# A change to a kernel

A Trainium2 kernel in raw Bass. Each change is traced through the code before it is run; then its result is given, and at the end why.

## The inputs

From the reference program:

~~~python
D_MODEL = 1024
BATCH = 1
SEQ = 256
DEPTH = 1
CHUNK = 64
N_MEM = 256
HEAD_DIM = 64
D_MIX = D_MODEL
FOX_HEADS = D_MIX // 2 // HEAD_DIM
CHK_HEADS = D_MIX // 2 // HEAD_DIM
D_FOX = FOX_HEADS * HEAD_DIM
D_CHK = CHK_HEADS * HEAD_DIM
LEFT_CHUNKS = 8
BAND = (LEFT_CHUNKS + 1) * CHUNK
MAX_REL = 128
N_REL = 2 * MAX_REL + 1
Q_BLOCK = 128
MEM_HEADS = 4
MEM_HEAD_DIM = D_MODEL // MEM_HEADS
D_FF = 4 * D_MODEL
EPS = 1e-6
D_IN = 3 * D_FOX + FOX_HEADS + 3 * D_CHK
GDN_HEAD_K = 128
GDN_HEAD_V = 128
GDN_HEADS = D_MODEL // GDN_HEAD_V
GDN_CONV = 4
GDN_CHUNK = 64
GDN_QK_DIM = GDN_HEADS * GDN_HEAD_K
GDN_V_DIM = GDN_HEADS * GDN_HEAD_V
GDN_CONV_DIM = 2 * GDN_QK_DIM + GDN_V_DIM
ATT_HEAD_DIM = 128
ATT_HEADS = D_MODEL // ATT_HEAD_DIM
ATT_KV_HEADS = 2
ATT_Q_DIM = ATT_HEADS * ATT_HEAD_DIM
ATT_KV_DIM = ATT_KV_HEADS * ATT_HEAD_DIM
IDX_HEADS = 8
IDX_DIM = 64
TOPK_MAX = 256
ROPE_THETA = 500000.0
ROPE_FRACTION = 4
D_FF_2 = 4 * D_MODEL
_drawn_inputs = setup_inputs
def setup_inputs(seed=0):
    out = dict(first_inputs(seed))
    for name, value in second_inputs(seed + 1).items():
        if name != "x":
            out[name + "_2"] = value
    return out
def setup_inputs(seed=0):
    import zlib
    import numpy as np
    out = dict(_drawn_inputs(seed))
    spreads = {}
    factors = {'norm_mix_g_2': 6.238,
     'gdn_norm_g_2': 8.0,
     'q_norm_g_2': 23.12,
     'k_norm_g_2': 22.991,
     'norm_mlp_g_2': 15.334}
    for name, (base, spread) in spreads.items():
        noise = np.random.default_rng([zlib.crc32(name.encode()), seed]).standard_normal(out[name].shape)
        drawn = base * np.exp(spread * noise) if base else spread * noise
        out[name] = __import__('jax').numpy.asarray(drawn.astype(out[name].dtype))
    for name, factor in factors.items():
        out[name] = (out[name] * factor).astype(out[name].dtype)
    return out
~~~

## The kernel

This version passes the check below. Parts that the changes do not touch are left out, as marked.

~~~python
from contextlib import ExitStack
import numpy as np
import concourse.bass as bass
from concourse import mybir
F32 = mybir.dt.float32
F32R = mybir.dt.float32r
ALU = mybir.AluOpType
ACT = mybir.ActivationFunctionType
AX_X = mybir.AxisListType.X
P = 128
S = 256
NT = S // P
D = 1024
KC = D // P
# ... lines 15 to 22 left out
GH, GD = 8, 128
# ... lines 24 to 28 left out
RAW_SLOTS = 4
SPLIT_SLOTS = 3
AHEAD = SPLIT_SLOTS - 1
C_ID, C_CAUSAL, C_ZERO, C_SEL, C_DMASK = 0, 128, 384, 640, 648
C_LEVEL = C_DMASK + P
LEVELS = 7
BLOCK, FIRST = 16, 4
# ... lines 36 to 39 left out
N_CONST = C_ISIN + NT * IR
# ... lines 41 to 82 left out
    units, of = [], {}
# ... lines 84 to 97 left out
        of[tag] = of.get(tag, []) + ids
# ... lines 99 to 139 left out
class Count:
    def __init__(self):
        self.seen = {}
    def wait(self, eng, sem, k=1):
        key = (id(eng), id(sem))
        self.seen[key] = self.seen.get(key, 0) + k
        eng.wait_ge(sem, self.seen[key])
def build_program(nc, w, consts, small, rel, out):
    units, of = weight_units(w)
    NU = len(units)
    ctx = ExitStack()
    with ctx:
        def sb(name, shape, dt=F32, at=ctx):
            return at.enter_context(nc.sbuf_tensor("s_" + name, shape, dt))
        def sem(name):
            return ctx.enter_context(nc.semaphore(name))
# ... lines 156 to 160 left out
        h_hi = sb("h_hi", [P, KC, S], F32R)
        h_lo = sb("h_lo", [P, KC, S], F32R)
        x = sb("x", [P, NT, D])
        xn = sb("xn", [P, NT, D])
        cst = sb("cst", [P, N_CONST])
# ... lines 166 to 171 left out
        gpost = sb("gpost", [P, D])
# ... lines 173 to 184 left out
        junk = sb("junk", [P, 512])
# ... lines 186 to 241 left out
        b0.close()
        b1 = ExitStack()
        khat = sb("khat", [P, NT, GH, GD], at=b1)
        kb = sb("kb", [P, NT, GH, GD], at=b1)
        qh = sb("qh", [P, NT, GH, GD], at=b1)
        vb = sb("vb", [P, NT, GH, GD], at=b1)
        kdec = sb("kdec", [P, GH, GD], at=b1)
# ... lines 249 to 257 stand in the diff
        cin = sb("cin", [P, 2, 3 + S], at=c1)
# ... lines 259 to 267 stand in the diff
        S1 = sb("S1", [P, GH, GD], at=b3)
        b3.close()
        a0.close()
        a1 = ExitStack()
        khT = sb("khT", [P, NT, GH, P], at=a1)
        kbqT = sb("kbqT", [P, NT, 2, GH, P], at=a1)
        a1.close()
        a2 = ExitStack()
        Tm = sb("Tm", [P, 2, 4, P], at=a2)
        Um = [sb("Um0", [P, 2, 4, P], at=a2), Um1]
        Bt = sb("Bt", [P, 2, 4, P], at=a2)
        Yb = sb("Yb", [P, 2, 4, P], at=a2)
        a2.close()
        acc = [ctx.enter_context(nc.psum_tensor(f"acc{i}", [P, 512], F32)) for i in range(4)]
        aux = [ctx.enter_context(nc.psum_tensor(f"aux{i}", [P, 512], F32)) for i in range(4)]
        w_loaded = [sem(f"w_loaded{i}") for i in range(RAW_SLOTS)]
        w_hi_done, w_lo_done, unit_done = sem("w_hi_done"), sem("w_lo_done"), sem("unit_done")
        tile_done = sem("tile_done")
        acc_free = [sem(f"acc_free{i}") for i in range(4)]
        x_in, id_in, gain_in, mem_in, cst_in, small_in, rel_in, gpost_in = [sem(n) for n in (
            "x_in", "id_in", "gain_in", "mem_in", "cst_in", "small_in", "rel_in", "gpost_in")]
        ss_done, rstd_done, diag_done, nt_tr, nt_hi, nt_lo = [sem(n) for n in (
            "ss_done", "rstd_done", "diag_done", "nt_tr", "nt_hi", "nt_lo")]
        ws_hi_done, ws_lo_done, ws_mm, narrow_copied, narrow_done = [sem(n) for n in (
            "ws_hi_done", "ws_lo_done", "ws_mm", "narrow_copied", "narrow_done")]
        set_done, rel_done = sem("set_done"), sem("rel_done")
        fb_mm, fb_done = sem("fb_mm"), sem("fb_done")
        gate_v, gate_a, gate_tr, gate_ct, sel_done = [sem(n) for n in ("gate_v", "gate_a", "gate_tr", "gate_ct", "sel_done")]
        sc_done, l_done, p_done, pt_done, ptc_done, pv_done, rinv_done, y_done = [sem(n) for n in (
            "sc_done", "l_done", "p_done", "pt_done", "ptc_done", "pv_done", "rinv_done", "y_done")]
        r2_done = sem("r2_done")
        x_done, relu_done, hid_tr, hid_hi_done, hid_lo_done = [sem(n) for n in (
            "x_done", "relu_done", "hid_tr", "hid_hi_done", "hid_lo_done")]
        mq_tr, mq_copied = sem("mq_tr"), sem("mq_copied")
        stored = sem("stored")
        g2_in, g2_a, g2_g, g2_tr, g2_ct, g2_sel, g2_tm, g2_eg = [sem("g2_" + n) for n in ("in", "a", "g", "tr", "ct", "sel", "tm", "eg")]
        set2_done, ik_done, rope_i, iqT_mm, iqT_copied = [sem(n) for n in (
            "set2_done", "ik_done", "rope_i", "iqT_mm", "iqT_copied")]
        idx_mm, idx_relu, idx_acc, aqk_ss, aqk_rms, aqk_scaled, aqk_done, aT_mm, aT_copied = [sem(n) for n in (
            "idx_mm", "idx_relu", "idx_acc", "aqk_ss", "aqk_rms", "aqk_scaled", "aqk_done", "aT_mm", "aT_copied")]
        conv_done, conv2_done, tanh_done, qkv_done = [sem(n) for n in ("conv_done", "conv2_done", "tanh_done", "qkv_done")]
        gate_tanh, tok_mm, tok_copied, tok_sq, tok_ss, tok_rms, tok_done = [sem(n) for n in (
# ... lines 310 to 316 stand in the diff
        r_mm, r_copied, x_mm, x_scaled, rhs_done, qs_mm, qs_done, v_mm, v_copied, o_mm, o_done, o_ss, o_rms, merged_done = [
            sem("out_" + n) for n in ("r_mm", "r_copied", "x_mm", "x_scaled", "rhs", "qs_mm", "qs_done", "v_mm", "v_copied",
                                      "o_mm", "o_done", "o_ss", "o_rms", "merged")]
        def ident():
            return cst[:, C_ID:C_ID + P]
# ... lines 322 to 351 left out
        def unit_mm(pe, u, hi, lo, fresh=None, parts=range(4)):
            def chunk_ready(k):
                if fresh is not None:
                    pe.wait_ge(nt_lo, fresh + k + 1)
# ... lines 356 to 390 left out
        def pair_mm(pe, u, hi, lo, fresh=None, before_t=None, within=None):
# ... lines 392 to 396 left out
            for t in range(NT):
# ... lines 398 to 400 left out
                for v in (u, u + 1):
                    r = units[v]
                    wh, wl = w_hi[v % SPLIT_SLOTS], w_lo[v % RAW_SLOTS]
                    for kk in range(4):
# ... lines 405 to 409 left out
                        if fresh is not None:
                            pe.wait_ge(nt_lo, fresh + KC * t + k + 1)
# ... lines 412 to 422 left out
        def tile_mm(pe, u, t, hi, lo, fresh=None, parts=range(4)):
            r = units[u]
            o, ts = acc[r["banks"][t]][:], slice(t * P, (t + 1) * P)
            wh, wl = w_hi[u % SPLIT_SLOTS], w_lo[u % RAW_SLOTS]
            for kk in parts:
                k, cs = r["k0"] + kk, slice(kk * 512, (kk + 1) * 512)
                if t == 0:
                    pe.wait_ge(w_lo_done, 4 * u + kk + 1)
                if fresh is not None:
                    pe.wait_ge(nt_lo, fresh + KC * t + k + 1)
                pe.matmul(o, hi[:, k, ts], wh[:, cs], start=r["first"] and kk == 0, stop=False)
                pe.matmul(o, hi[:, k, ts], wl[:, cs], start=False, stop=False)
                i = pe.matmul(o, lo[:, k, ts], wh[:, cs], start=False, stop=r["last"] and kk == 3)
            return i
        def four(bank):
            return bank[:].rearrange("p (h s) -> p h s", h=4)
        def quad_pe(pe, bank, src, t, g):
            for c in range(4):
                k = 4 * g + c
                i = pe.transpose(bank[:, c * P:(c + 1) * P], src[:, t, k * P:(k + 1) * P], ident())
            i.then_inc(nt_tr, 1)
        def quad_act(act, bank, t, g):
            N.wait(act, nt_tr)
            act.activation(h_hi[:, 4 * g:4 * g + 4, t * P:(t + 1) * P], four(bank), ACT.Copy).then_inc(nt_hi, 4)
        def quad_dve(dve, bank, t, g):
            N.wait(dve, nt_hi, 4)
            hs = (slice(None), slice(4 * g, 4 * g + 4), slice(t * P, (t + 1) * P))
            dve.tensor_tensor(h_lo[hs], four(bank), h_hi[hs].bitcast(F32), ALU.subtract).then_inc(nt_lo, 4)
# ... lines 451 to 458 left out
        def gain_dve(dve, n, t, g):
            N.wait(dve, nt_hi, 4)
            for c in range(4):
                k, ts = 4 * g + c, slice(t * P, (t + 1) * P)
                dve.scalar_tensor_tensor(h_lo[:, k, ts], tile_bank(t, g)[:, c * P:(c + 1) * P], gcol[:, GAIN[n], k:k + 1],
                                         h_hi[:, k, ts].bitcast(F32), ALU.mult, ALU.subtract).then_inc(nt_lo, 1)
# ... lines 465 to 490 left out
        def square(act, n, g, t, piece):
# ... lines 492 to 496 left out
            act.activation(junk[:], piece, ACT.Square, scale=s, accum_out=stat[:, c:c + 1]).then_inc(ss_done, 1)
# ... lines 498 to 527 left out
        def nt_dve_scale(dve, n, src, dst):
            for t in range(NT):
                N.wait(dve, rstd_done)
                c = 4 * NCOL[n] + t
                dve.tensor_scalar(dst[:, t, :], src[:, t, :], rstd[:, c:c + 1], None, ALU.mult).then_inc(diag_done, 1)
# ... lines 533 to 597 left out
        def y_dve(dve, t, g):
            N.wait(dve, nt_hi, 4)
            for c in range(4):
                k, ts = 4 * g + c, slice(t * P, (t + 1) * P)
                dve.scalar_tensor_tensor(h_lo[:, k, ts], Y_BANK[t][g][:, c * P:(c + 1) * P], gcol[:, GAIN["y"], k:k + 1],
                                         h_hi[:, k, ts].bitcast(F32), ALU.mult, ALU.subtract).then_inc(nt_lo, 1)
        def evac_b(act, u, dst, scale=1.0):
            act.wait_ge(unit_done, u + 1)
            act.activation(dst, acc[units[u]["banks"][0]][:], ACT.Copy, scale=scale).then_inc(acc_free[units[u]["banks"][0]], 1)
# ... lines 607 to 622 left out
        def at_dve_mask(dve, i, it):
            dve.wait_ge(sc_done, i + 1)
            if i >= 2:
                dve.wait_ge(p_done, i - 1)
# ... lines 627 to 636 left out
        def at_act_exp(act, i, it):
# ... lines 638 to 641 left out
            act.activation(bufs(i)[1][:, i % 3, 0:nk], bufs(i)[0][:, i % 2, 0:nk], ACT.Exp, bias=nmax[:, i:i + 1], scale=it.get("row", -1.0),
                           accum_out=rsum[:, i:i + 1]).then_inc(p_done, 1)
# ... lines 644 to 923 left out
        EVAC_B = {"fq": (fqT, 0.125), "fk": (fkT, 1.0), "cq": (cqT, 0.125), "ck": (ckT, 1.0), "mk": (mkT, 1.0), "mq": (mqT, 0.0625)}
# ... lines 925 to 934 left out
        def evacuate(act, tag, j):
            u = of[tag][j]
            if tag in EVAC_B:
                dst, scale = EVAC_B[tag]
# ... lines 939 to 1006 left out
        def both(ap, n=NT):
            return ap.unsqueeze(1).broadcast_to([ap.shape[0], n] + list(ap.shape[1:]))
# ... lines 1009 to 1022 left out
        def gates2_dve(dve):
# ... lines 1024 to 1027 left out
            dve.scalar_tensor_tensor(g16[2], g16[1], -1.0, both(A_EXP), ALU.mult, ALU.mult).then_inc(g2_g, 1)
# ... lines 1029 to 1041 left out
        def gates2_pool(pool):
            pool.wait_ge(g2_ct, 2)
            pool.tensor_tensor(sel_l[0:40], both(sel_a[0:40, :], 8),
                               cst[0:40, C_SEL:C_SEL + 8].unsqueeze(2).broadcast_to([40, 8, S]), ALU.mult).then_inc(g2_sel, 1)
# ... lines 1046 to 1053 left out
        def rope(dve, v, t, parts):
            n = parts[0][2][0].shape[-1]
            heads = parts[-1][1]
# ... lines 1057 to 1071 left out
        def ik_act(act):
            act.wait_ge(narrow_done, 2)
            act.wait_ge(g2_in, 1)
            for t in range(NT):
                c = t * 88 + 16
                act.activation(iqk[:, t, IH:IH + 2, :], both(aux[1][:, c:c + ID]), ACT.Copy).then_inc(ik_done, 1)
# ... lines 1078 to 1197 left out
        def aqk_act(act):
            for j in range(5):
                act.wait_ge(aT_mm, j + 1)
                dst = aqT[:, 2 * j:2 * j + 2, :] if j < 4 else akT[:, 0:2, :]
                act.activation(dst, aux[j % 4][:], ACT.Copy, scale=hcol[:, j // 4:j // 4 + 1]).then_inc(aT_copied, 1)
        def qkv_act_in(act, j):
# ... lines 1204 to 1212 left out
            for tap in (3, 2, 1, 0):
                dst = qkvT[:, c, :] if tap == 3 else cprod[:, j % 2, tap, :]
                i = act.activation(dst, acc[b][:, S:2 * S], ACT.Copy, scale=conv_h[:, c, tap:tap + 1])
            i.then_inc(acc_free[b], 1)
        def conv_pool(pool, j):
            wait_read(pool, of["qkv"][j])
            c = 2 * j + 1
            for tap in (2, 1, 0):
                d = 3 - tap
                if d > 1:
                    pool.drain()
                i = pool.tensor_tensor(qkvT[:, c, d:S], qkvT[:, c, d:S], cprod[:, j % 2, tap, 0:S - d], ALU.add)
            i.then_inc(conv_done, 1)
        def conv_dve(dve, j):
            wait_read(dve, of["qkv"][j])
            c = 2 * j
            for tap in range(4):
                tw, src, dst = conv_h[:, c, tap:tap + 1], cin[:, j % 2, tap:tap + S], qkvT[:, c, :]
# ... lines 1231 to 1236 left out
        def qkv_act_tanh(act, j):
            act.wait_ge(conv_done, j + 1)
            act.wait_ge(conv2_done, j + 1)
            if j >= 2:
                act.wait_ge(qkv_done, j - 1)
            act.activation(tanh_c[:, j % 2, :], qkvT[:, 2 * j:2 * j + 2, :].rearrange("p m s -> p (m s)"), ACT.Tanh).then_inc(tanh_done, 1)
        def qkv_dve(dve, j):
            dve.wait_ge(tanh_done, j + 1)
            v = qkvT[:, 2 * j:2 * j + 2, :].rearrange("p m s -> p (m s)")
            dve.scalar_tensor_tensor(v, tanh_c[:, j % 2, :], 1.0, v, ALU.add, ALU.mult).then_inc(qkv_done, 1)
# ... lines 1247 to 1256 left out
        def gate_dve(dve, tag, j):
# ... lines 1258 to 1261 left out
            for t in range(NT):
# ... lines 1263 to 1267 left out
                elif tag == "ga":
                    i = dve.scalar_tensor_tensor(zg[:, t, cs], th, 1.0, zg[:, t, cs], ALU.add, ALU.mult)
                else:
                    i = dve.scalar_tensor_tensor(xn[:, t, cs], th, 1.0, xn[:, t, cs], ALU.add, ALU.mult)
                i.then_inc(acc_free[b], 1)
        def gate_norm_dve(dve, t):
            v = zg[:, t, :].rearrange("p (h d) -> p h d", d=GD)
            dve.tensor_tensor(v, v, both(gq4[:], GH), ALU.mult)
        TOK = [(kind, n, g) for kind in (0, 1, 2) for n in range(NT) for g in range(2)]
        squares = kdec[:].rearrange("p (j h) d -> p j (h d)", j=2)
# ... lines 1278 to 1283 stand in the diff
                i = pe.transpose(aux[b % 4][:, hh * P:(hh + 1) * P], qkvT[:, kind * 8 + 4 * g + hh, n * P:(n + 1) * P], ident())
            i.then_inc(tok_mm, 1)
        def tok_act(act, b):
            kind, n, g = TOK[b]
            act.wait_ge(tok_mm, b + 1)
            if kind < 2:
# ... lines 1290 to 1292 left out
            dst = {1: khat, 0: qh, 2: vb}[kind][:, n, 4 * g:4 * g + 4, :]
            act.activation(dst, aux[b % 4][:].rearrange("p (h d) -> p h d", h=4), ACT.Copy).then_inc(tok_copied, 1)
        def tok_dve(dve, b):
            kind, n, g = TOK[b]
            if kind < 2:
                dve.wait_ge(tok_sq, b + 1)
                c = 20 + (0 if kind == 1 else 16) + 8 * n + 4 * g
                dve.tensor_reduce(hsum[:, c:c + 4], squares[:, b % 2, :].rearrange("p (h d) -> p h d", d=GD), AX_X, ALU.add).then_inc(tok_ss, 1)
        def tok_rms_pool(pool, kind):
            pool.wait_ge(tok_ss, 4 + 4 * kind)
# ... lines 1303 to 1311 left out
        def tok_scale_dve(dve, k):
            n = k % 2
            if k == 0:
                dve.wait_ge(tok_rms, 2)
                dve.wait_ge(tok_copied, 8)
                dve.wait_ge(g2_eg, 1)
            if k < 2:
                dve.tensor_tensor(khat[:, n], khat[:, n], per_head(hrms[:, 20 + 8 * n:28 + 8 * n]), ALU.mult).then_inc(tok_done, 1)
            elif k < 4:
                dve.wait_ge(tok_done, n + 1)
                dve.tensor_tensor(kb[:, n], khat[:, n], per_head(BETA[:, n, :]), ALU.mult).then_inc(tok_done, 1)
            elif k < 6:
                dve.tensor_tensor(qh[:, n], qh[:, n], per_head(hrms[:, 36 + 8 * n:44 + 8 * n]), ALU.mult).then_inc(tok_done, 1)
            else:
                dve.wait_ge(tok_copied, 12)
                dve.tensor_tensor(vb[:, n], vb[:, n], per_head(BETA[:, n, :]), ALU.mult).then_inc(tok_done, 1)
        BACK = [(kind, n, g) for kind in range(3) for n in range(NT) for g in range(2)]
        def back_pe(pe, b):
            kind, n, g = BACK[b]
            pe.wait_ge(tok_done, 2 * kind + n + 1)
            if b < 4:
# ... lines 1333 to 1338 stand in the diff
            i.then_inc(back_mm, 1)
        def back_act(act, b):
            kind, n, g = BACK[b]
            act.wait_ge(back_mm, b + 1)
            dst = khT[:, n, 4 * g:4 * g + 4, :] if kind == 0 else kbqT[:, n, kind - 1, 4 * g:4 * g + 4, :]
# ... lines 1344 to 1351 stand in the diff
                i = pe.matmul(aux[b][:, hh * P:(hh + 1) * P], sel_l[0:40, 4 * g + hh, ts], sel_r[0:40, ts], start=True, stop=True)
            i.then_inc(dt_mm, 1)
        def dt_dve(dve, b):
            n, g = b // 2, b % 2
            dve.wait_ge(dt_mm, b + 1)
            dve.tensor_tensor(DT[:, n, 4 * g:4 * g + 4, :], aux[b][:].rearrange("p (h s) -> p h s", h=4),
                              both(cst[:, C_DMASK:C_DMASK + P], 4), ALU.add).then_inc(dt_add, 1)
        def dt_act(act, b):
            n, g = b // 2, b % 2
            act.wait_ge(dt_add, b + 1)
            v = DT[:, n, 4 * g:4 * g + 4, :]
            act.activation(v, v, ACT.Exp).then_inc(dt_done, 1)
        def kdec_dve(dve):
# ... lines 1365 to 1387 stand in the diff
        T_BANK = (aux[2], acc[FREE[0]])
        U_BANK = (aux[3], acc[FREE[1]])
        R_BANK = tuple(acc[(b + 2) % 4] for b in FREE)
        NLEV = LEVELS - FIRST
        def bt_event(n, l, g):
            return 2 * (NLEV * n + l - FIRST) + g + 1
        t_event = bt_event
        def y_event(n, l, g):
# ... lines 1396 to 1431 stand in the diff
                m, n = i + 1, BLOCK - 1 - i
                t = blk_t[:, 0:m * n].rearrange("p (c j) -> p c j", j=n)
                dve.drain()
                dve.tensor_tensor(t, blk_u[:, 0:m, i:i + 1].broadcast_to([P, m, n]), blk_a[:, i:i + 1, m:].broadcast_to([P, m, n]), ALU.mult)
                dve.drain()
                e = dve.tensor_tensor(blk_u[:, 0:m, m:], blk_u[:, 0:m, m:], t, ALU.subtract)
            e.then_inc(blk_done, 1)
        def inv_pool(pool, n):
# ... lines 1440 to 1454 stand in the diff
        def inv_tr_pe(pe, n, l, g):
            pe.wait_ge(t_done, t_event(n, l - 1, g))
            for hh in range(4):
                i = pe.transpose(U_BANK[g][:, hh * P:(hh + 1) * P], Tm[:, g, hh, :], ident())
            i.then_inc(ut_mm, 1)
        def inv_pe(pe, n, between):
            for l in range(FIRST, LEVELS):
                for g in range(2):
                    pe.wait_ge(bt_done, bt_event(n, l, g))
                    if l == FIRST:
# ... lines 1465 to 1484 left out
        def inv_act_u(act, n, l, g):
            act.wait_ge(ut_mm, u_event(n, l, g))
            act.activation(Um[n][:, g], four(U_BANK[g]), ACT.Copy).then_inc(u_copied, 1)
        def inv_act(act, n, after):
            for l in range(FIRST - 1, LEVELS):
                for g in range(2):
                    act.wait_ge(y_mm, y_event(n, l, g))
                    dst = Tm if l < FIRST else Yb
                    act.activation(dst[:, g], four(aux[g]), ACT.Copy).then_inc(y_copied, 1)
# ... lines 1494 to 1496 left out
        def inv_dve(dve, n, after):
            for l in range(FIRST, LEVELS):
                for g in range(2):
                    dve.wait_ge(ty_mm, t_event(n, l, g))
                    dve.tensor_tensor(Tm[:, g], Tm[:, g], four(T_BANK[g]), ALU.subtract).then_inc(t_done, 1)
                after(l)
        def heads(pe, bank, g, f):
            for hh in range(4):
                a, b = f(4 * g + hh, hh)
                i = pe.matmul(bank[:, hh * P:(hh + 1) * P], a, b, start=True, stop=True)
            return i
        def res_pe(pe, k):
            for g in range(2):
                if k == 0:
                    pe.wait_ge(u_copied, u_event(0, LEVELS, g))
# ... lines 1512 to 1518 stand in the diff
                    heads(pe, R_BANK[g], g, lambda h, hh: (kdec[:, h, :], vnew[:, h, :])).then_inc(r_mm, 1)
                if k == 3:
                    pe.wait_ge(r_copied, 4 + g + 1)
                    heads(pe, R_BANK[g], g, lambda h, hh: (kbqT[:, 1, 0, h, :], S1[:, h, :])).then_inc(x_mm, 1)
                if k == 4:
                    pe.wait_ge(x_scaled, g + 1)
                    heads(pe, R_BANK[g], g, lambda h, hh: (kbqT[:, 1, 1, h, :], S1[:, h, :])).then_inc(qs_mm, 1)
                if k == 5:
                    pe.wait_ge(u_copied, u_event(1, LEVELS, g))
                    pe.wait_ge(rhs_done, g + 1)
                    pe.wait_ge(qs_done, g + 1)
# ... lines 1530 to 1536 stand in the diff
                act.wait_ge(r_mm, 2 * k + g + 1)
                act.activation(d[:, 4 * g:4 * g + 4, :], four(R_BANK[g]), ACT.Copy).then_inc(r_copied, 1)
        def vnew_act(act):
            for g in range(2):
                act.wait_ge(v_mm, g + 1)
                act.activation(vnew[:, 4 * g:4 * g + 4, :], four(R_BANK[g]), ACT.Copy).then_inc(v_copied, 1)
        def decayed(dve, g):
            return EG[:, 1, 4 * g:4 * g + 4].unsqueeze(2).broadcast_to([P, 4, GD])
        def sq4(g):
            return sqb[:, g, :].rearrange("p (h d) -> p h d", h=4)
        def rhs_dve(dve):
            for g in range(2):
                dve.wait_ge(x_mm, g + 1)
                dve.tensor_tensor(sq4(g), four(R_BANK[g]), decayed(dve, g), ALU.mult).then_inc(x_scaled, 1)
# ... lines 1551 to 1553 left out
        def qs_dve(dve):
            for g in range(2):
                dve.wait_ge(qs_mm, g + 1)
                dve.wait_ge(rhs_done, g + 1)
                dve.tensor_tensor(sq4(g), four(R_BANK[g]), decayed(dve, g), ALU.mult).then_inc(qs_done, 1)
        def o_dve(dve):
            for g in range(2):
                dve.wait_ge(o_mm, g + 1)
                dve.wait_ge(qs_done, g + 1)
                dve.tensor_tensor(vb[:, 1, 4 * g:4 * g + 4, :], four(aux[2 + g]), sq4(g), ALU.add).then_inc(o_done, 1)
        def merge_act(act, n, g):
            if n == 0:
                act.wait_ge(r_copied, 2 + g + 1)
            else:
                act.wait_ge(o_done, g + 1)
            if 8 * n + 4 * g:
                act.wait_ge(o_ss, 8 * n + 4 * g)
            for hh in range(4):
                c = 52 + 8 * n + 4 * g + hh
                act.activation(junk[:, hh * P:(hh + 1) * P], vb[:, n, 4 * g + hh, :], ACT.Square,
                               accum_out=hsum[:, c:c + 1]).then_inc(o_ss, 1)
# ... lines 1575 to 1580 left out
        def merge_dve(dve, n, g):
            dve.wait_ge(o_rms, 2 * n + g + 1)
            dve.drain()
            for hh in range(4):
                h = 4 * g + hh
                o, c = vb[:, n, h, :], 52 + 8 * n + h
                dve.scalar_tensor_tensor(o, o, hrms[:, c:c + 1], zg[:, n, h * GD:(h + 1) * GD], ALU.mult, ALU.mult)
            dve.drain()
            cs = slice(g * 512, (g + 1) * 512)
            dve.scalar_tensor_tensor(xn[:, n, cs], xn[:, n, cs], 0.5, vb[:, n, 4 * g:4 * g + 4, :].rearrange("p h d -> p (h d)"),
                                     ALU.mult, ALU.add).then_inc(merged_done, 1)
# ... lines 1592 to 1611 left out
        def _(sp):
            xr = w["x"][0].rearrange("(t p) d -> p t d", p=P)
            for t in range(NT):
                sp.dma_start(x[:, t, :], xr[:, t, :]).then_inc(x_in, 16)
            sp.dma_start(cst[:, 0:P], consts[:, 0:P]).then_inc(id_in, 16)
            sp.dma_start(sm[:, 0:V_NARROW], small[:, 0:V_NARROW]).then_inc(gain_in, 16)
            gpos = {of["fk"][0]: ("g_mix_post", 0), of["mo"][0]: ("g_mem_post", 4), of["ff2"][0]: ("g_ff_post", 8)}
            for u in range(NU):
                if u == 2:
                    sp.dma_start(sm[:, V_NARROW:], small[:, V_NARROW:]).then_inc(small_in, 16)
                    sp.dma_start(cst[:, P:], consts[:, P:]).then_inc(cst_in, 16)
                if u == 3:
                    sp.dma_start(mem[:], w["mem"][0].rearrange("(t p) d -> p t d", p=P)).then_inc(mem_in, 16)
                if u == 5:
                    sp.dma_start(relb[:], rel).then_inc(rel_in, 16)
                if u in gpos:
                    name, n = gpos[u]
# ... lines 1629 to 1635 stand in the diff
                    sp.wait_ge(unit_done, u - RAW_SLOTS + 1)
                dst = w_raw[u % RAW_SLOTS][:].rearrange("p (c n) -> p c n", c=units[u]["src"].shape[1])
                sp.dma_start(dst, units[u]["src"]).then_inc(w_loaded[u % RAW_SLOTS], 16)
            for g in range(2):
                for t in range(NT):
                    wait_added(sp, "down", g, t)
                    cs = slice(g * 512, (g + 1) * 512)
                    sp.dma_start(out[t * P:(t + 1) * P, cs], x[:, t, cs]).then_inc(stored, 16)
            sp.wait_ge(stored, 16 * 2 * NT)
        @block.gpsimd
        def _(pool):
# ... lines 1647 to 1651 left out
            pool.wait_ge(cst_in, 16)
            pool.tensor_tensor(sel_l[0:8], sel_r[0:8, :].unsqueeze(1).broadcast_to([8, 8, S]),
                               cst[0:8, C_SEL:C_SEL + 8].unsqueeze(2).broadcast_to([8, 8, S]), ALU.mult).then_inc(sel_done, 1)
# ... lines 1655 to 1664 left out
                        {"mpre": rstd_pool, "ff": r2_pool}[pre](pool, pre, t)
            gates2_pool(pool)
            conv_pool(pool, 0)
            conv_pool(pool, 1)
            aqk_pool(pool)
            for j in range(2, 10):
# ... lines 1671 to 1679 stand in the diff
                merge_pool(pool, 0, g)
            merge_pool(pool, 1, 0)
            merge_pool(pool, 1, 1)
            for t in range(NT):
                r2_pool(pool, "mlp2", t)
        @block.scalar
        def _(act):
# ... lines 1687 to 1801 left out
            def gate_tick(q):
                advance_hi(act, of[GATES[q][0]][GATES[q][1]])
                if gate_pair(q):
                    gate_act(act, *gate_pair(q))
# ... lines 1806 to 1813 left out
            for b in range(6, 8):
                tok_act(act, b)
            gate_tick(4)
            qkv_act_in(act, 11)
            qkv_act_tanh(act, 10)
# ... lines 1819 to 1824 stand in the diff
            for b in range(12):
# ... lines 1826 to 1835 stand in the diff
            for g in range(2):
                inv_act_u(act, 0, LEVELS, g)
            def after(l):
                if l < FIRST:
                    res_act(act, 0)
# ... lines 1841 to 1848 stand in the diff
            quad_act(act, aux[0], 0, 0)
            for g in range(2):
                inv_act_u(act, 1, LEVELS, g)
            quad_act(act, aux[1], 0, 1)
            vnew_act(act)
            for g in range(2):
                merge_act(act, 1, g)
            for g in range(2):
                quad_act(act, aux[g], 1, g)
            for q in range(4):
                advance_hi(act, of["out2"][1], q)
            advance_hi(act, of["out2"][2])
# ... lines 1861 to 1872 left out
        def _(dve):
# ... lines 1874 to 1990 left out
            def gate_tick(q):
                advance_lo(dve, of[GATES[q][0]][GATES[q][1]])
                if gate_pair(q):
                    gate_dve(dve, *gate_pair(q))
# ... lines 1995 to 2000 left out
            advance_lo(dve, of["qkv"][11])
            conv_dve(dve, 10)
            for b in range(6, 8):
                tok_dve(dve, b)
            gate_tick(4)
# ... lines 2006 to 2029 stand in the diff
            def after(l):
                if l == FIRST:
# ... lines 2032 to 2041 stand in the diff
            o_dve(dve)
            for g in range(2):
                merge_dve(dve, 1, g)
            for g in range(2):
                quad_dve(dve, aux[g], 1, g)
            for q in range(4):
                advance_lo(dve, of["out2"][1], q)
            plain_add(dve, "out2", 0)
            advance_lo(dve, of["out2"][2])
            plain_add(dve, "out2", 1, [0])
            for q in (0, 1):
                advance_lo(dve, of["out2"][-1], q)
# ... lines 2054 to 2067 left out
        def _(pe):
# ... lines 2069 to 2072 left out
            def mm(tag, *js, hi=h_hi, lo=h_lo, fresh=False, parts=range(4)):
                for j in js or range(len(of[tag])):
                    first = fresh and j < (2 if units[of[tag][j]]["form"] == "A" else 1)
                    unit_mm(pe, of[tag][j], hi, lo, normed[0] - KC if first else None, parts)
            def hidden_mm(tag):
                for j in range(len(of[tag]) - 2):
                    if j < len(of[tag]) // 2:
                        pe.wait_ge(hid_lo_done, HB["ff1" if tag == "ff2" else "up"] + 2 * j + 2)
# ... lines 2081 to 2134 left out
            fresh = normed[0]
# ... lines 2136 to 2142 left out
            tile_mm(pe, u0, 1, h_hi, h_lo, fresh).then_inc(unit_done, 1)
            tile_mm(pe, u1, 1, h_hi, h_lo, fresh).then_inc(unit_done, 1)
# ... lines 2145 to 2152 left out
            fresh = normed[0]
# ... lines 2154 to 2172 left out
            tile_mm(pe, u0, 1, h_hi, h_lo, fresh).then_inc(unit_done, 1)
            tile_mm(pe, u1, 1, h_hi, h_lo, fresh).then_inc(unit_done, 1)
# ... lines 2175 to 2187 left out
            def between(j):
                if j % 2:
                    mm("aq", 2 + j // 8, parts=[j // 2 % 4])
            idx_scores(pe, "pe", between)
            for k, (tag, j) in enumerate(TOPK_UNITS):
                mm(tag, j)
                if k == 5:
                    aqk_pe(pe)
            pe.wait_ge(aT_copied, 5)
            wait_copied(pe, "akv")
            def between(i):
                for j, q in dsa_parts(i):
# ... lines 2200 to 2221 stand in the diff
                inv_tr_pe(pe, 0, LEVELS, g)
            inv_first_pe(pe, 1)
# ... lines 2224 to 2234 stand in the diff
            res_pe(pe, 5)
            banks_free(pe, u0)
            tile_mm(pe, u0, 0, h_hi, h_lo, fresh, (0, 1))
            res_pe(pe, 6)
# ... lines 2239 to 2247 stand in the diff
            tile_mm(pe, u0, 1, h_hi, h_lo, fresh, (2, 3)).then_inc(unit_done, 1)
            tile_mm(pe, u1, 1, h_hi, h_lo, fresh).then_inc(unit_done, 1)
            tile_mm(pe, u3, 0, h_hi, h_lo, fresh).then_inc(tile_done, 1)
            tile_mm(pe, u2, 1, h_hi, h_lo, fresh).then_inc(unit_done, 1)
            tile_mm(pe, u3, 1, h_hi, h_lo, fresh, (0, 1))
            x_tile("out2", 0)
            tile_mm(pe, u3, 1, h_hi, h_lo, fresh, (2, 3)).then_inc(unit_done, 1)
# ... lines 2255 to 2274 left out
~~~

## The check

Each version is built for the chip and then run in the instruction-level simulator with its race detector on. The run must end, and the outputs must be finite and agree with the reference within bounds. A version can fail by a data race, a semaphore race, a deadlock, NaN or inf, wrong values, a read of memory that it has not written, or a refusal by the build. The simulator fills memory that was never written with NaN and refuses most reads of bytes that still belong to an earlier tile.

## Change 1, to the kernel above

~~~diff
--- before.py
+++ after.py
@@ -249,9 +249,6 @@
         tanh_g = sb("tanh_g", [P, 2, 512], at=b1)
         Um1 = sb("Um1", [P, 2, 4, P], at=b1)
         sqb = sb("sqb", [P, 2, 512], at=b1)
-        blk_a = sqb[:, 0, 0:BLOCK * BLOCK].rearrange("p (i j) -> p i j", j=BLOCK)
-        blk_u = sqb[:, 0, BLOCK * BLOCK:2 * BLOCK * BLOCK].rearrange("p (i j) -> p i j", j=BLOCK)
-        blk_t = sqb[:, 1, 0:64]
         b1.close()
         c1 = ExitStack()
         sb("under_conv", [P, 4 * NT * D + GH * GD + 2 * 512], at=c1)
@@ -259,9 +256,15 @@
         tanh_c = sb("tanh_c", [P, 2, 512], at=c1)
         c1.close()
         b2 = ExitStack()
-        APT = sb("APT", [P, NT, GH, 2, P], at=b2)
-        DT = sb("DT", [P, NT, GH, P], at=b2)
+        APT = sb("APT", [P, 2, NT, GH, P], at=b2)
         b2.close()
+        d2 = ExitStack()
+        sb("under_DT", [P, 4 * NT * D + GH * GD + 2 * 512], at=d2)
+        DT = sb("DT", [P, NT, GH, P], at=d2)
+        d2.close()
+        blk_a = junk[:, 0:BLOCK * BLOCK].rearrange("p (i j) -> p i j", j=BLOCK)
+        blk_u = junk[:, BLOCK * BLOCK:2 * BLOCK * BLOCK].rearrange("p (i j) -> p i j", j=BLOCK)
+        blk_t = gpost[:, 0:64]
         b3 = ExitStack()
         sb("under_APT", [P, NT * GH * 2 * P], at=b3)
         vnew = sb("vnew", [P, GH, GD], at=b3)
@@ -310,7 +313,8 @@
             "gate_tanh", "tok_mm", "tok_copied", "tok_sq", "tok_ss", "tok_rms", "tok_done")]
         back_mm, back_copied, dt_mm, dt_add, dt_done, kdec_done, ap_mm, ap_done = [sem(n) for n in (
             "back_mm", "back_copied", "dt_mm", "dt_add", "dt_done", "kdec_done", "ap_mm", "ap_done")]
-        blk_out, blk_in, blk_done, blk_back, um_zero = [sem(n) for n in ("blk_out", "blk_in", "blk_done", "blk_back", "um_zero")]
+        blk_zero, blk_out, blk_in, blk_done, blk_back, a_done, p_done, p_mm = [sem(n) for n in (
+            "blk_zero", "blk_out", "blk_in", "blk_done", "blk_back", "a_done", "p_part_done", "p_part_mm")]
         um_in = [sem("um_in0"), sem("um_in1")]
         bt_done, t_done, y_mm, y_copied, ty_mm, ut_mm, u_copied = [sem("inv_" + n) for n in (
             "bt", "t", "y_mm", "y_copied", "ty_mm", "ut_mm", "u_copied")]
@@ -1278,6 +1282,8 @@
         def tok_pe(pe, b):
             kind, n, g = TOK[b]
             pe.wait_ge(qkv_done, 4 * kind + 4)
+            if kind == 2:
+                pe.wait_ge(dt_add, b - 7)
             if b >= 4:
                 pe.wait_ge(tok_copied, b - 3)
             for hh in range(4):
@@ -1333,6 +1339,8 @@
                 pe.wait_ge(tok_copied, 9 + b)
             if b >= 4:
                 pe.wait_ge(back_copied, b - 3)
+            if kind == 2:
+                pe.wait_ge(a_done, b - 7)
             src = (khat, kb, qh)[kind]
             for hh in range(4):
                 i = pe.transpose(aux[b % 4][:, hh * P:(hh + 1) * P], src[:, n, 4 * g + hh, :], ident())
@@ -1344,8 +1352,8 @@
             act.activation(dst, aux[b % 4][:].rearrange("p (h s) -> p h s", h=4), ACT.Copy).then_inc(back_copied, 1)
         def dt_pe(pe, b):
             n, g = b // 2, b % 2
+            pe.wait_ge(tok_copied, b + 5)
             if b == 0:
-                pe.wait_ge(back_copied, 12)
                 pe.wait_ge(g2_sel, 1)
             for hh in range(4):
                 ts = slice(n * P, (n + 1) * P)
@@ -1365,23 +1373,19 @@
             dve.wait_ge(dt_done, 2)
             dve.tensor_tensor(kdec[:], khat[:, 0], DT[:, 0, :, P - 1:P].broadcast_to([P, GH, GD]), ALU.mult).then_inc(kdec_done, 1)
             dve.wait_ge(kdec_done, 1)
-        def ap_pe(pe, b):
-            n, h = b // 4, 2 * (b % 4)
-            if b < 4:
-                pe.wait_ge(dt_add, b + 1)
-            else:
-                pe.wait_ge(ap_done, b - 3)
-            for hh in range(2):
-                i = pe.matmul(aux[b % 4][:, hh * S:(hh + 1) * S], khT[:, n, h + hh, :], kbqT[:, n, :, h + hh, :], start=True, stop=True)
-            i.then_inc(ap_mm, 1)
-        def ap_dve(dve, b):
-            n, h = b // 4, 2 * (b % 4)
-            dve.wait_ge(ap_mm, b + 1)
-            dve.wait_ge(dt_done, 2 * n + 1 + (b % 4) // 2)
-            for hh in range(2):
-                i = dve.tensor_tensor(APT[:, n, h + hh], aux[b % 4][:, hh * S:(hh + 1) * S].rearrange("p (k s) -> p k s", k=2),
-                                      both(DT[:, n, h + hh, :]), ALU.mult)
-            i.then_inc(ap_done, 1)
+        def ap_pe(pe, k, b):
+            n, g = b // 2, b % 2
+            pe.wait_ge(back_copied, 8 + 4 * k)
+            for hh in range(4):
+                h = 4 * g + hh
+                i = pe.matmul(aux[b][:, hh * P:(hh + 1) * P], khT[:, n, h, :], kbqT[:, n, k, h, :], start=True, stop=True)
+            i.then_inc((ap_mm, p_mm)[k], 1)
+        def ap_dve(dve, k, b):
+            n, g = b // 2, b % 2
+            dve.wait_ge((ap_mm, p_mm)[k], b + 1)
+            dve.wait_ge(dt_done, b + 1)
+            hs = slice(4 * g, 4 * g + 4)
+            dve.tensor_tensor(APT[:, k, n, hs, :], four(aux[b]), DT[:, n, hs, :], ALU.mult).then_inc((a_done, p_done)[k], 1)
         def level(l):
             return both(cst[:, C_LEVEL + l * P:C_LEVEL + (l + 1) * P], 4)
         FREE = (0, 1) if units[of["gb"][2]]["banks"][0] else (2, 3)
@@ -1396,36 +1400,33 @@
             return 2 * ((NLEV + 1) * n + l - FIRST + 1) + g + 1
         def u_event(n, l, g):
             return 2 * (NLEV * n + l - FIRST - 1) + g + 1
-        def block_rows(n, b):
-            return slice((n * 8 + b) * GH, (n * 8 + b + 1) * GH)
-        blk_dram = nc.dram_tensor("blk_dram", (2, NT, P // BLOCK, GH, BLOCK, BLOCK), F32, kind="Internal").ap()
+        PITCH = BLOCK * (P + 1)
+        blk_dram = [nc.dram_tensor(name, (NT, GH, P // BLOCK, PITCH), F32, kind="Internal").ap() for name in ("blk_a_dram", "blk_u_dram")]
+        def rows_dram(d, n):
+            return d[n].rearrange("h b q -> h (b q)")[:, 0:P * P].rearrange("h (r c) -> r h c", c=P)
+        def diagonal_dram(d):
+            return d.rearrange("n h b q -> (n h b) q")[:, 0:BLOCK * P].rearrange("p (i c) -> p i c", c=P)[:, :, 0:BLOCK]
+        def blocks_zero_sp(sp):
+            sp.wait_ge(cst_in, 16)
+            flat = blk_dram[1].rearrange("n h b q -> (n h b q)").rearrange("(p k f) -> p k f", p=P, k=BLOCK)
+            sp.dma_start(flat, cst[:, C_ZERO:C_ZERO + P + 1].unsqueeze(1).broadcast_to([P, BLOCK, P + 1])).then_inc(blk_zero, 16)
         def blocks_in_sp(sp):
             for n in range(NT):
-                sp.wait_ge(ap_done, 4 * (n + 1))
-                for b in range(P // BLOCK):
-                    bs = slice(b * BLOCK, (b + 1) * BLOCK)
-                    sp.dma_start(blk_dram[0, n, b].rearrange("h i j -> i h j"), APT[bs, n, :, 0, bs]).then_inc(blk_out, 16)
-            sp.wait_ge(blk_out, 16 * NT * P // BLOCK)
-            sp.dma_start(blk_a, blk_dram[0].rearrange("n b h i j -> (n b h) i j")).then_inc(blk_in, 16)
+                sp.wait_ge(a_done, 2 * (n + 1))
+                sp.dma_start(rows_dram(blk_dram[0], n), APT[:, 0, n]).then_inc(blk_out, 16)
+            sp.wait_ge(blk_out, 16 * NT)
+            sp.dma_start(blk_a, diagonal_dram(blk_dram[0])).then_inc(blk_in, 16)
         def blocks_out_sp(sp):
+            sp.wait_ge(blk_zero, 16)
             sp.wait_ge(blk_done, 1)
-            sp.dma_start(blk_dram[1].rearrange("n b h i j -> (n b h) i j"), blk_u).then_inc(blk_back, 16)
-            sp.wait_ge(um_zero, 1)
+            sp.dma_start(diagonal_dram(blk_dram[1]), blk_u).then_inc(blk_back, 16)
             sp.wait_ge(blk_back, 16)
             for n in range(NT):
-                for b in range(P // BLOCK):
-                    bs = slice(b * BLOCK, (b + 1) * BLOCK)
-                    dst = Um[n][bs].rearrange("i g h j -> i (g h) j")[:, :, bs]
-                    sp.dma_start(dst, blk_dram[1, n, b].rearrange("h i j -> i h j")).then_inc(um_in[n], 16)
-        def blocks_pool(pool):
-            pool.wait_ge(ap_done, 8)
-            pool.wait_ge(qkv_done, 12)
-            pool.memset(Um[0][:], 0.0)
-            pool.memset(Um[1][:], 0.0).then_inc(um_zero, 1)
+                sp.dma_start(Um[n][:].rearrange("p g h s -> p (g h) s"), rows_dram(blk_dram[1], n)).then_inc(um_in[n], 16)
         def blocks_unit_dve(dve):
-            dve.memset(sqb[:, 0, BLOCK * BLOCK:2 * BLOCK * BLOCK], 0.0)
+            dve.memset(junk[:, BLOCK * BLOCK:2 * BLOCK * BLOCK], 0.0)
             dve.drain()
-            dve.memset(sqb[:, 0, BLOCK * BLOCK:2 * BLOCK * BLOCK:BLOCK + 1], 1.0)
+            dve.memset(junk[:, BLOCK * BLOCK:2 * BLOCK * BLOCK:BLOCK + 1], 1.0)
         def blocks_dve(dve):
             dve.wait_ge(blk_in, 16)
             for i in range(BLOCK - 1):
@@ -1440,15 +1441,15 @@
             for l in range(FIRST, LEVELS):
                 for g in range(2):
                     if l == FIRST:
-                        pool.wait_ge(ap_done, 4 * (n + 1))
+                        pool.wait_ge(p_done, 4)
                         if n:
                             pool.wait_ge(y_mm, y_event(0, LEVELS - 1, g))
                     else:
                         pool.wait_ge(y_mm, y_event(n, l - 1, g))
-                    pool.tensor_tensor(Bt[:, g], APT[:, n, 4 * g:4 * g + 4, 0, :], level(l), ALU.mult).then_inc(bt_done, 1)
+                    pool.tensor_tensor(Bt[:, g], APT[:, 0, n, 4 * g:4 * g + 4, :], level(l), ALU.mult).then_inc(bt_done, 1)
         def inv_first_pe(pe, n):
             for g in range(2):
-                pe.wait_ge(um_in[n], 16 * P // BLOCK)
+                pe.wait_ge(um_in[n], 16)
                 for hh in range(4):
                     i = pe.transpose(aux[g][:, hh * P:(hh + 1) * P], Um[n][:, g, hh, :], ident())
                 i.then_inc(y_mm, 1)
@@ -1512,7 +1513,7 @@
                     heads(pe, R_BANK[g], g, lambda h, hh: (Um[0][:, g, hh, :], vb[:, 0, h, :])).then_inc(r_mm, 1)
                 if k == 1:
                     pe.wait_ge(r_copied, g + 1)
-                    heads(pe, R_BANK[g], g, lambda h, hh: (APT[:, 0, h, 1, :], vnew[:, h, :])).then_inc(r_mm, 1)
+                    heads(pe, R_BANK[g], g, lambda h, hh: (APT[:, 1, 0, h, :], vnew[:, h, :])).then_inc(r_mm, 1)
                 if k == 2:
                     pe.wait_ge(kdec_done, 1)
                     pe.wait_ge(r_copied, 2 + g + 1)
@@ -1530,7 +1531,7 @@
                     heads(pe, R_BANK[g], g, lambda h, hh: (Um[1][:, g, hh, :], vb[:, 1, h, :])).then_inc(v_mm, 1)
                 if k == 6:
                     pe.wait_ge(v_copied, g + 1)
-                    heads(pe, aux[2 + g], g, lambda h, hh: (APT[:, 1, h, 1, :], vnew[:, h, :])).then_inc(o_mm, 1)
+                    heads(pe, aux[2 + g], g, lambda h, hh: (APT[:, 1, 1, h, :], vnew[:, h, :])).then_inc(o_mm, 1)
         def res_act(act, k):
             d = (vnew, vb[:, 0], S1)[k]
             for g in range(2):
@@ -1629,7 +1630,9 @@
                     if n:
                         sp.wait_ge(x_done, n)
                     sp.dma_start(gpost[:], w[name].broadcast_to([P, D])).then_inc(gpost_in, 16)
-                if u == of["out2"][2]:
+                if u == of["ff2"][0]:
+                    blocks_zero_sp(sp)
+                if u == of["out2"][0]:
                     blocks_in_sp(sp)
                     blocks_out_sp(sp)
                 if u >= RAW_SLOTS:
@@ -1671,9 +1674,8 @@
                 conv_pool(pool, j)
             tok_rms_pool(pool, 0)
             conv_pool(pool, 10)
+            conv_pool(pool, 11)
             tok_rms_pool(pool, 1)
-            conv_pool(pool, 11)
-            blocks_pool(pool)
             for n in range(NT):
                 inv_pool(pool, n)
             for g in range(2):
@@ -1819,6 +1821,8 @@
             gate_tick(5)
             qkv_act_tanh(act, 11)
             gate_tick(6)
+            for b in range(4):
+                dt_act(act, b)
             act.wait_ge(qkv_done, 12)
             for b in range(8, 12):
                 tok_act(act, b)
@@ -1826,10 +1830,7 @@
                 back_act(act, b)
                 if b == 3:
                     gate_tick(7)
-            gate_tick(8)
-            for b in range(4):
-                dt_act(act, b)
-            for q in range(9, 12):
+            for q in range(8, 12):
                 gate_tick(q)
             gate_act(act, *GATES[11])
             inv_act(act, 0, lambda l: None)
@@ -1841,8 +1842,9 @@
                 if l == FIRST:
                     res_act(act, 1)
                     res_act(act, 2)
-                if l > FIRST:
-                    merge_act(act, 0, l - FIRST - 1)
+                if l == FIRST + 1:
+                    for g in range(2):
+                        merge_act(act, 0, g)
                 if l == LEVELS - 1:
                     advance_hi(act, of["out2"][0])
             inv_act(act, 1, after)
@@ -2006,24 +2008,24 @@
             conv_dve(dve, 11)
             qkv_dve(dve, 10)
             gate_tick(5)
-            tok_scale_dve(dve, 0)
             qkv_dve(dve, 11)
-            for k in range(1, 4):
+            for k in range(4):
                 tok_scale_dve(dve, k)
+            for b in range(4):
+                dt_dve(dve, b)
             gate_tick(6)
             for k in range(4, 8):
                 tok_scale_dve(dve, k)
-            for q in range(7, 9):
-                gate_tick(q)
+            kdec_dve(dve)
+            gate_tick(7)
+            blocks_unit_dve(dve)
             for b in range(4):
-                dt_dve(dve, b)
-            kdec_dve(dve)
-            blocks_unit_dve(dve)
-            for b in range(8):
-                ap_dve(dve, b)
-            gate_tick(9)
+                ap_dve(dve, 0, b)
+            for b in range(4):
+                ap_dve(dve, 1, b)
+            gate_tick(8)
             blocks_dve(dve)
-            for q in range(10, 12):
+            for q in range(9, 12):
                 gate_tick(q)
             gate_dve(dve, *GATES[11])
             inv_dve(dve, 0, lambda l: gate_norm_dve(dve, l - FIRST) if l < FIRST + NT else None)
@@ -2032,10 +2034,10 @@
                     rhs_dve(dve)
                 if l == FIRST + 1:
                     qs_dve(dve)
+                    merge_dve(dve, 0, 0)
                 if l == LEVELS - 1:
+                    merge_dve(dve, 0, 1)
                     advance_lo(dve, of["out2"][0])
-                    for g in range(2):
-                        merge_dve(dve, 0, g)
             inv_dve(dve, 1, after)
             for g in range(2):
                 quad_dve(dve, aux[g], 0, g)
@@ -2200,22 +2202,28 @@
                     mm("qkv", j, parts=[q])
             attention_pe(pe, DSA, I_DSA, between)
             pe.wait_ge(y_done, I_DSA + len(DSA))
-            for b in range(12):
+            for b in range(8):
                 tok_pe(pe, b)
                 if b in (2, 5):
                     mm("qkv", 10 + b // 3)
-                if b == 7:
-                    mm("ga", 0, 1, 2)
-            for b in range(12):
-                back_pe(pe, b)
-                if b == 3:
-                    mm("ga", 3)
+            mm("ga", 0, 1)
             for b in range(4):
                 dt_pe(pe, b)
-                mm("gb", 0, parts=[b])
-            for b in range(8):
-                ap_pe(pe, b)
-            mm("gb", 1, 2, 3)
+                mm("ga", 2, parts=[b])
+            for b in range(8, 12):
+                tok_pe(pe, b)
+            for b in range(4):
+                back_pe(pe, b)
+            mm("ga", 3)
+            for b in range(4, 8):
+                back_pe(pe, b)
+            for b in range(4):
+                ap_pe(pe, 0, b)
+            for b in range(8, 12):
+                back_pe(pe, b)
+            for b in range(4):
+                ap_pe(pe, 1, b)
+            mm("gb")
             inv_first_pe(pe, 0)
             inv_pe(pe, 0, lambda slot: None)
             for g in range(2):
@@ -2224,11 +2232,12 @@
             wait_copied(pe, "gb")
             res_pe(pe, 0)
             inv_pe(pe, 1, lambda slot: res_pe(pe, slot + 1) if slot < 4 else None)
-            for g in range(2):
-                pe.wait_ge(merged_done, g + 1)
-                quad_pe(pe, aux[g], xn, 0, g)
+            pe.wait_ge(merged_done, 1)
+            quad_pe(pe, aux[0], xn, 0, 0)
             for g in range(2):
                 inv_tr_pe(pe, 1, LEVELS, g)
+            pe.wait_ge(merged_done, 2)
+            quad_pe(pe, aux[1], xn, 0, 1)
             u0, u1, u2, u3 = of["out2"]
             fresh = normed[0]
             normed[0] += NT * KC
@@ -2239,9 +2248,10 @@
             tile_mm(pe, u0, 0, h_hi, h_lo, fresh, (2, 3))
             tile_mm(pe, u1, 0, h_hi, h_lo, fresh)
             banks_free(pe, u2)
-            tile_mm(pe, u2, 0, h_hi, h_lo, fresh)
+            tile_mm(pe, u2, 0, h_hi, h_lo, fresh, (0, 1, 2))
             pe.wait_ge(merged_done, NT + 1)
             quad_pe(pe, aux[0], xn, 1, 0)
+            tile_mm(pe, u2, 0, h_hi, h_lo, fresh, (3,))
             tile_mm(pe, u0, 1, h_hi, h_lo, fresh, (0, 1))
             pe.wait_ge(merged_done, NT + 2)
             quad_pe(pe, aux[1], xn, 1, 1)
~~~

### Trace

1. The hunks, in order.
 - Allocation: `blk_a`, `blk_u` move to `junk` and `blk_t` to `gpost`. `APT` becomes `[P, 2, NT, GH, P]`; `DT` moves behind `under_DT`.
 - Semaphores: `um_zero` goes; `blk_zero`, `a_done`, `p_done`, `p_mm` arrive.
 - `tok_pe`, `back_pe`, `dt_pe`: new bank waits on `dt_add`, `a_done`, `tok_copied`.
 - `ap_pe`, `ap_dve`: split into k = 0 and k = 1.
 - Block DMAs: a pitched DRAM layout, `blocks_zero_sp`, and no `blocks_pool`.
 - `inv_pool`: waits `p_done` for 4 instead of `ap_done`. `inv_first_pe`: waits 16.
 - `res_pe`: new `APT` indices.
 - SP, Pool, ACT, DVE and PE programs: reordered, with finer merge ordering.

2. Memory. In floats per partition, khat, kb, qh and vb take 2048 each, kdec 1024, tanh_g 1024, Um1 1024, sqb 1024. `under_DT` is 8192 + 1024 + 1024 = 10240, so `DT` (2048) lies on Um1 and sqb, and also on cin and tanh_c, which start at the same offset. `APT` starts where khat does: `APT[:, 0]` lies on khat and `APT[:, 1]` on kb. Does `dt_dve` overwrite a live tanh_c? It follows `qkv_dve(dve, 11)` on Vector, whose own `tok_done` waits in `tok_scale_dve` k = 2 and 3 come between the two and cover it, and its `dt_mm` wait does not concern tanh_c. The readers of cin and tanh_c are Vector instructions issued earlier; the last tanh_c writer was waited for by `tanh_done`. No live value is lost there.

3. Bank reuse. `dt_pe` b writes aux[b] after `tok_copied >= b + 5`, hence after tok b + 4. `tok_pe` for b = 8, 9, 11 waits `dt_add` 1, 2, 4, matching aux[0], aux[1], aux[3]. `ap_pe(0, b)` waits `back_copied` 8, so both kind 0 and kind 1 have been copied out. `back_pe` 8 to 11 wait `a_done` 1 to 4, and `ap_pe(1, b)` waits `back_copied` 12. These banks are covered.

4. Is `APT[:, 0]` written by `ap_dve` while khat is still read? `kdec_dve` reads khat earlier on Vector and waits for its own completion. PE's transposes of khat and kb are finished once `back_copied` is 8, which `ap_mm` inherits. The Vector writes themselves are safe.

5. DRAM layout. PITCH = 16 * 129 = 2064, eight of them 16512, of which 16384 are used as rows. Block b, row i, column j is at 2064b + 128i + j = 128(16b + i) + 16b + j, the diagonal element. The zero fill covers 2 * 8 * 8 * 2064 = 264192 = 128 * 16 * 129, and the source needs 129 of the 256 columns after `C_ZERO`. `blk_out` reaches 32 = 16 * NT before the read-back, `blk_zero` is waited before the diagonal write, and `blk_back` before `um_in`. As the Trainium skill's DMA page requires, each dependent DMA waits for the full count. `Um[n]` takes one DMA, so 16 is right.

6. The new semaphore names. The line `blk_zero, blk_out, blk_in, blk_done, blk_back, a_done, p_done, p_mm = [sem(n) ...]` binds `p_done` to `sem("p_part_done")`. Is that Python name already in use? Yes: in the same function, `sc_done, l_done, p_done, pt_done, ... = [sem(n) ...]` binds it for attention. The string differs, so two hardware semaphores exist, but the local variable holds only the later one. The nested functions look the variable up when called, after both assignments.

7. Who then increments it? `at_act_exp` ends `.then_inc(p_done, 1)` once per attention item, and `at_dve_mask` waits `p_done` for i - 1. Both now use the "p_part_done" semaphore, so attention stays consistent within itself. `ap_dve(dve, 1, b)` adds four more through `(a_done, p_done)[k]`.

8. How high is it when Pool arrives? Each attention item adds one, and the final DSA group starts at item index `I_DSA` with everything counted on one semaphore. The item lists are left out, but the mask has two slots, exp three, and eight DSA heads exist alone (`ATT_HEADS` = 1024 / 128 = 8). PE executes `pe.wait_ge(y_done, I_DSA + len(DSA))` before the first `tok_pe`, so the attention exps precede the tok transposes. At that point the count is at least 4, with no part of `ap_dve` having run.

9. Pool's order is now `tok_rms_pool(pool, 0)`, conv 10, conv 11, `tok_rms_pool(pool, 1)`, then `inv_pool`. The last `tok_rms_pool` waits `tok_ss` 8, meaning only tok b = 0..7 have been reduced. Its remaining lines are left out, yet it feeds `tok_rms`, and `tok_scale_dve` k = 0 waits `tok_rms` 2 before khat is scaled, so it cannot be waiting for anything after that.

10. First trip of `inv_pool`, n = 0, l = 4, g = 0: `pool.wait_ge(p_done, 4)` passes at once. Pool then reads `APT[:, 0, 0, 0:4, :]` and writes `Bt[:, 0]`. Does any other wait order this after `ap_dve(dve, 0, 0)`? With n = 0 the `y_mm` wait is skipped. `conv_done`, `tok_ss` and attention all precede `ap_dve`. The removed `blocks_pool` carried `pool.wait_ge(ap_done, 8)`, and the old `ap_done` wait in `inv_pool` is gone too. Nothing remains. The g = 1 trip is the same; at l = 5 the `y_mm` wait finally holds Pool.

11. The bytes read are khat's. `tok_scale_dve` k = 0 writes `khat[:, 0]` after `tok_rms`, with no Pool read awaited, and `ap_dve(0, 0)` writes `APT[:, 0, 0]` later. Both are unordered with the Pool read. The write is unsafe as well: a2 restarts at khT, so Bt (floats 2048 to 3071, after Tm and Um0) lies on the start of kbqT, which `back_act` kind 1 writes and `ap_pe` reads, again with no wait on Pool's write.

12. Could it be reported otherwise? As a semaphore matter, the four DVE increments follow the attention increments, and the wait is met by ACT's increments in queue order; it is simply the wrong count. NaN is less likely, since the khat bytes already hold finite copied values. Wrong values would follow, but the unordered accesses come earlier.

13. Forecast: the bank waits and DRAM layout hold, while the rebound `p_done` lets Pool start the first level products before `APT` exists. That occurs on every schedule, so a data race between Pool and Vector or ACT on the khat/APT and kbqT/Bt bytes is expected first.

Verdict before the run: it fails with a data race (chance of passing: 4 in 100).

### Result

The version read memory that it had not written, or went out of bounds.

~~~text
RuntimeError: Attempt to read data for sbuf tensor s_APT (id: 91) accessed memory that's potentially conflicting with
  - s_khat (line 153, 
~~~

## Trying a fix

Steps 6 to 11 found the fault. The refused read of `s_APT` is consistent with step 10's Pool read, admitted by the attention count in the rebound `p_done`; `s_khat` is the earlier owner named in step 11. The message is cut after "line 153". A distinct Python name is needed.

~~~diff
--- before.py
+++ after.py
@@ -314,5 +314,5 @@
         back_mm, back_copied, dt_mm, dt_add, dt_done, kdec_done, ap_mm, ap_done = [sem(n) for n in (
             "back_mm", "back_copied", "dt_mm", "dt_add", "dt_done", "kdec_done", "ap_mm", "ap_done")]
-        blk_zero, blk_out, blk_in, blk_done, blk_back, a_done, p_done, p_mm = [sem(n) for n in (
+        blk_zero, blk_out, blk_in, blk_done, blk_back, a_done, part_done, p_mm = [sem(n) for n in (
             "blk_zero", "blk_out", "blk_in", "blk_done", "blk_back", "a_done", "p_part_done", "p_part_mm")]
         um_in = [sem("um_in0"), sem("um_in1")]
@@ -1386,5 +1386,5 @@
             dve.wait_ge(dt_done, b + 1)
             hs = slice(4 * g, 4 * g + 4)
-            dve.tensor_tensor(APT[:, k, n, hs, :], four(aux[b]), DT[:, n, hs, :], ALU.mult).then_inc((a_done, p_done)[k], 1)
+            dve.tensor_tensor(APT[:, k, n, hs, :], four(aux[b]), DT[:, n, hs, :], ALU.mult).then_inc((a_done, part_done)[k], 1)
         def level(l):
             return both(cst[:, C_LEVEL + l * P:C_LEVEL + (l + 1) * P], 4)
@@ -1442,5 +1442,5 @@
                 for g in range(2):
                     if l == FIRST:
-                        pool.wait_ge(p_done, 4)
+                        pool.wait_ge(part_done, 4)
                         if n:
                             pool.wait_ge(y_mm, y_event(0, LEVELS - 1, g))
~~~

Four `ap_dve(dve, 1, b)` calls now alone raise `part_done`, after all k = 0 writes on Vector, so Pool's wait for 4 covers both `APT` halves and the last reads of khT and kbqT. Attention regains its own semaphore. No count or allocation changes. The remaining risk is a fault hidden behind this one, in the reordered merge or in the new homes of the blocks in `junk` and `gpost`, whose other users are partly left out. Chance of passing: 84 in 100.

The patched version passed the check.

The run passed, so with `part_done` the refused read is gone; the patched version was not run on a chip. The patch cures the fault and gives up no printed part of the change: the reordering and the wait for 4 stay. The forecast's "the last reads of khT and kbqT" is false for kbqT: `res_pe` reads `kbqT[:, 1, 0, h, :]` later, outside the bytes of `Bt`. The printed lines show no other place to mend.

## Why change 1 failed

The deciding rule is the check's own: most reads of bytes that still belong to an earlier tile are refused, and Pool's read here is one of them. Before the change, the `ap_done` waits in `inv_pool` and `blocks_pool` held Pool until the products existed.

A chip would be harmed (not run): engines synchronise only through semaphores, by the Trainium skill's architecture page, so nothing would keep `Bt` from being built from khat.

The trace in hindsight. Steps 6 to 11 reach the real cause. Step 12 went wrong: it asks "Could it be reported otherwise?" and weighs only a semaphore race, NaN and wrong values, then asserts that "the unordered accesses come earlier". It never tests the refusal of a read of an earlier tile's bytes, although the check states that rule and step 11 had just written "The bytes read are khat's." Ownership alone refuses that read, whatever the ordering analysis finds. Step 13 carried the omission into the forecast. A slip in step 2 decides nothing: only cin starts at the offset of `DT`; tanh_c follows cin and still lies under `DT`.

The unordered accesses of step 11 are real in the printed code: the `Bt` write over kbqT has no wait either. The patched version does not have this second fault, because `part_done` at 4 follows `back_copied` 12 by way of `ap_pe(1, b)`.

To carry over. When a change adds names to a scope, search for each one already bound there, since nested functions use the binding in force when they are called. When a too-early wait then exposes a buffer that shares bytes with an older one, test the first read against the checker's ownership rule before calling it a race.
